# A change to a kernel

A Trainium2 kernel in Tile. Each change is traced through the code before it is run; then its result is given, and at the end why.

## The inputs

From the reference program:

~~~python
D_MODEL = 1024
BATCH = 1
SEQ = 1024
DEPTH = 2
CHUNK = 64
N_MIXERS = 2
EPS = 1e-6
RET_HEADS = 4
RET_QK_DIM = D_MODEL // RET_HEADS
RET_V_DIM = 2 * D_MODEL // RET_HEADS
RET_QK_WIDTH = RET_HEADS * RET_QK_DIM
RET_WIDTH = RET_HEADS * RET_V_DIM
ROPE_BASE = 10000.0
ATT_HEADS = 16
ATT_HEAD_DIM = 2 * D_MODEL // ATT_HEADS
ATT_WIDTH = ATT_HEADS * ATT_HEAD_DIM
LEFT_CHUNKS = 8
BAND = (LEFT_CHUNKS + 1) * CHUNK
MAX_REL = 2 * CHUNK
N_RET_LAYERS = (DEPTH + 1) // 2
N_ATT_LAYERS = DEPTH // 2
DEPTH_2 = 1
POOL_WINDOWS = (2, 4, 8, 16)
POOL_WIDTH = D_MODEL // 2
POOL_GROUP = POOL_WIDTH // len(POOL_WINDOWS)
N_HEADS = 8
QK_NOPE = 64
QK_ROPE = 32
QK_HEAD = QK_NOPE + QK_ROPE
V_HEAD = 64
ATTN_WIDTH = N_HEADS * V_HEAD
Q_LORA = D_MODEL // 4
KV_LORA = D_MODEL // 8
MIX_WIDTH = POOL_WIDTH + ATTN_WIDTH
IN_SPLITS = (POOL_WIDTH, POOL_WIDTH, Q_LORA, KV_LORA, QK_ROPE, ATTN_WIDTH)
IN_WIDTH = sum(IN_SPLITS)
ROPE_THETA = 10000.0
Q_BLOCK = 128
def setup_inputs(seed=0):
    out = dict(first_inputs(seed))
    for name, value in second_inputs(seed + 1).items():
        if name != "x":
            out[name + "_2"] = value
    return out
def setup_inputs(seed=0):
    import zlib
    import numpy as np
    out = dict(_drawn_inputs(seed))
    spreads = {}
    factors = {'att_q_g': 8.0,
     'att_k_g': 8.0,
     'att_rel_bias': 2.772,
     'ada_b_2': 6.256,
     'norm_g_2': 6.959,
     'pool_scale_2': 8.0,
     'g_q_lat_2': 8.0,
     'w_uq_2': 5.587,
     'g_kv_lat_2': 8.0,
     'g_qnorm_2': 8.0,
     'g_knorm_2': 8.0}
    for name, (base, spread) in spreads.items():
        noise = np.random.default_rng([zlib.crc32(name.encode()), seed]).standard_normal(out[name].shape)
        drawn = base * np.exp(spread * noise) if base else spread * noise
        out[name] = __import__('jax').numpy.asarray(drawn.astype(out[name].dtype))
    for name, factor in factors.items():
        out[name] = (out[name] * factor).astype(out[name].dtype)
    return out
~~~

## The kernel

This version passes the check below. Parts that the changes do not touch are left out, as marked.

~~~python
import itertools
import math
from contextlib import ExitStack
import numpy as np
import concourse.bass as bass
import concourse.tile as tile
from concourse import mybir
from concourse.masks import make_identity
from concourse._compat import with_exitstack
F32 = mybir.dt.float32
F32R = mybir.dt.float32r
I32 = mybir.dt.int32
# ... lines 13 to 15 left out
DRAM = bass.MemoryType.DRAM
PSUM = bass.MemoryType.PSUM
P = 128
S = 1024
D = 1024
NT = S // P
# ... lines 22 to 30 left out
def _split_const(v, bits, n):
    parts = []
    for _ in range(n - 1):
        e = math.floor(math.log2(abs(v)))
        q = 2.0 ** (e - bits + 1)
        part = math.floor(v / q) * q
        parts.append(part)
        v -= part
    parts.append(float(np.float32(v)))
    return parts
PI_PARTS = _split_const(TWO_PI, 8, 4)
def _shape_consts():
# ... lines 43 to 55 stand in the diff
    edge = np.ones((4, 16), np.float32)
    for gi, w in enumerate((2, 4, 8, 16)):
        for t in range(8):
            lo, hi = max(t - w // 2, 0), t + (w - w // 2)
            edge[gi, t] = w / (hi - lo)
            tt = S - 8 + t
            lo, hi = tt - w // 2, min(tt + (w - w // 2), S)
            edge[gi, 8 + t] = w / (hi - lo)
    return {"k_dec": dec, "k_inv0": inv0, "k_inv2": inv2, "k_edge": edge.reshape(1, 64)}
_CONSTS = _shape_consts()
GAMMA = [1.0 - 2.0 ** (-5.0 - h) for h in range(4)]
@with_exitstack
def trio_kernel(ctx: ExitStack, tc: tile.TileContext, a: dict, out: bass.AP):
    nc = tc.nc
    uid = [0]
    def nm(s):
        uid[0] += 1
        return f"{s}_{uid[0]}"
    hp = ctx.enter_context(tc.tile_pool(name="hp", bufs=16))
    gp = ctx.enter_context(tc.tile_pool(name="gp", bufs=1))
    pst = {}
    dp = ctx.enter_context(tc.tile_pool(name="dp", bufs=1, space=DRAM))
    PS_MAIN = {"pj": 3, "ot": 1, "b1": 2, "b2": 1}
    PS_ATT = {"ot": 1, "b1": 3, "b2": 2}
    def open_psum(cfg):
        g = tc.tile_pool(name=nm("ps"), bufs=1, space=PSUM, reuse_waits="tile")
# ... lines 82 to 84 left out
    def bank(tag="pj"):
        return pst["ps"].tile([P, 512], F32, tag=tag, name=nm(tag), bufs=pst["cfg"][tag])
    def bank2():
        return pst["ps"].tile([P, 2, 512], F32, tag="b2", name=nm("b2"), bufs=pst["cfg"]["b2"])
    open_psum(PS_MAIN)
    def f5(cols=512):
        return gp.tile([P, 512], F32, tag="f5", name=nm("f5"), bufs=6)[:, :cols]
# ... lines 92 to 98 stand in the diff
    nc.vector.memset(ones, 1.0)
    nhalf = col(8, "nhalf")
    nc.vector.memset(nhalf, -0.5)
    halfpi = col(1, "halfpi")
    nc.vector.memset(halfpi, math.pi / 2)
    def tt(eng, o, i0, i1, op):
        eng.tensor_tensor(o, i0, i1, op=op)
    def sub_lo(eng, lo, src, hi):
        return eng.tensor_tensor(lo, src, hi.bitcast(F32), op=ALU.subtract)
    def rows_to_cols(dst, dram_rows, n, raw=False):
        r = gp.tile([32, P], F32, tag="rows", name=nm("rows"), bufs=2)
        nc.sync.dma_start(r[:n], dram_rows)
        ps = bank("b1")
        nc.tensor.transpose(ps[:, :n], r[:n, :], ident[:n, :n])
        nc.vector.tensor_copy(dst, ps[:, :n])
    def rstd_of(dst, ssq, inv_n, n):
        t = small(8)
        nc.gpsimd.tensor_scalar(t[:, :n], ssq, inv_n, EPS, op0=ALU.mult, op1=ALU.add)
        nc.gpsimd.tensor_tensor(dst, t[:, :n], nhalf[:, :n], op=ALU.pow)
    def stage(shape):
        return gp.tile(shape, F32, tag="wst", name=nm("wst"), bufs=2)
    def w_tile(shape):
        return (gp.tile(shape, F32R, tag="whi", name=nm("whi"), bufs=4),
                gp.tile(shape, F32R, tag="wlo", name=nm("wlo"), bufs=4))
    def split_w(st, shape, eng=None):
# ... lines 124 to 127 left out
    def load_w(src):
        for k0 in range(0, KB, 4):
            st = stage([P, 4, 256])
# ... lines 131 to 141 left out
        for _ in g:
            pass
    def merge(ga, ta, gb, tb, rest=False):
        done_a = done_b = 0.0
        while True:
            first = done_a / ta <= done_b / tb
            c = next(ga if first else gb, None)
            if c is None:
                if not rest:
                    drain(gb if first else ga)
                return
            if first:
                done_a += c
            else:
                done_b += c
# ... lines 157 to 159 left out
    def proj_t(hT, src, done):
        bg_slot()
        wt = list(load_w(src))
        for half in range(2):
            tk = slice(half * 512, half * 512 + 512)
            ps = [bank() for _ in range(2)]
            for k0, (hi, lo) in wt:
                for cb in range(2):
                    cs = slice(cb * P, cb * P + P)
# ... lines 169 to 175 left out
    def proj_n(hT, src, done):
        bg_slot()
        wt = list(load_w(src))
        for th in range(2):
            ps = [bank().rearrange("p (t c) -> p t c", t=2) for _ in range(2)]
            for k0, (hi, lo) in wt:
                for t4 in range(4):
                    t = 4 * th + t4
                    tk = slice(t * P, t * P + P)
                    o = ps[t4 // 2][:, t4 % 2, :]
# ... lines 186 to 191 left out
                    yield 0.65
                    if k0 == KB - 2 and t % 2 == 1:
                        done(2 * th + t4 // 2, ps[t4 // 2])
    def silu_cols(c_ap, name):
# ... lines 196 to 198 left out
        nc.scalar.activation(th, cc, AF.Tanh, scale=0.5)
        cs = col(8, name + "s")
        nc.vector.scalar_tensor_tensor(cs, th, 1.0, cc, op0=ALU.add, op1=ALU.mult)
# ... lines 202 to 208 stand in the diff
            (eng or nc.sync).dma_start(st, src[:, 2 * k2:2 * k2 + 2, c0:c0 + 512])
            for i in range(2):
                k = 2 * k2 + i
                if k == 0:
                    nc.vector.tensor_scalar(acc, st[:, 0, :], cs[:, 0:1], None, op0=ALU.mult)
                else:
                    nc.vector.scalar_tensor_tensor(acc, st[:, i, :], cs[:, k:k + 1], acc, op0=ALU.mult, op1=ALU.add)
        br = (alloc() if alloc else gp.tile([P, 2, 512], F32, tag="ast", name=nm("ast"), bufs=1))[0:1, 0, :]
        nc.sync.dma_start(br, b[:, c0:c0 + 512])
        nc.vector.tensor_tensor(acc[0:1, :], acc[0:1, :], br, op=ALU.add)
        return acc
    def ada_cols(acc):
        ps = bank("b1")
        for i in range(4):
            nc.tensor.matmul(ps[:, i:i + 1], acc[:, i * P:i * P + P], ones[:, 0:1], start=True, stop=True)
        return ps
    mods = {}
    def ada_prep(l, c_ap, g_ap):
        mods[l] = dict(cs=silu_cols(c_ap, f"c{l}"), A=col(8, f"A{l}"), B=col(8, f"B{l}"), ng=col(8, f"ng{l}"))
        rows_to_cols(mods[l]["ng"], g_ap.rearrange("o (k p) -> (o k) p", p=P), 8)
    def ada_col_steps(l, w, b, alloc=None, eng=None):
        m = mods[l]
        for c in range(2):
            sl = slice(4 * c, 4 * c + 4)
            acc = ada_chunk(m["cs"], w, b, 1024 + 512 * c, alloc, eng)
# ... lines 234 to 236 left out
            acc = ada_chunk(m["cs"], w, b, 512 * c, alloc, eng)
# ... lines 238 to 240 left out
    def ada_gate_steps(l, w, b, gscale=1.0):
        g = gp.tile([P, D], F32, tag="gate", name=nm("gate"))
        mods[l]["gate"] = g
        for c in range(2):
            acc = ada_chunk(mods[l]["cs"], w, b, 2048 + 512 * c)
# ... lines 246 to 267 left out
    def norm_pair(pool, l, hT, xts, tp):
        m = mods[l]
        xns = []
        ssq = small(8)
# ... lines 272 to 275 left out
        rs = small(8)
# ... lines 277 to 293 left out
    def load_wout(src, nk, c, colscale, alloc, wt, eng=None):
        cs = slice(512 * c, 512 * c + 512)
        for kp in range(nk // 2):
            st = stage([P, 2, 512])
            nc.sync.dma_start(st, src[:, 2 * kp:2 * kp + 2, cs])
            for i in range(2):
                k = 2 * kp + i
                hi, lo = alloc(k)
                if colscale is None:
                    nc.scalar.copy(hi, st[:, i, :])
                    sub_lo(eng or nc.vector, lo, st[:, i, :], hi)
                else:
                    sc = colscale[:, k:k + 1]
                    nc.scalar.activation(hi, st[:, i, :], AF.Copy, scale=sc)
                    nc.vector.scalar_tensor_tensor(lo, st[:, i, :], sc, hi.bitcast(F32),
                                                   op0=ALU.mult, op1=ALU.subtract)
                wt.append((hi, lo))
            yield 1.0
# ... lines 312 to 314 left out
    def split_y(y, yf, n):
        nc.scalar.copy(y[:, 0], yf)
        sub_lo(nc.gpsimd if n % 2 else nc.vector, y[:, 1], yf, y[:, 0])
    def f5y():
        return f5().rearrange("p (k c) -> p k c", k=4)
# ... lines 320 to 328 stand in the diff
                nc.tensor.matmul(ps, y[:, 0, i, :], hi, start=(k == 0), stop=False)
                nc.tensor.matmul(ps, y[:, 0, i, :], lo, start=False, stop=False)
                nc.tensor.matmul(ps, y[:, 1, i, :], hi, start=False, stop=(k == nk - 1))
                if i % 2:
                    yield 1.3
        done(t, ps)
    def out_first(l, w_out, nk, ys, x_src, x_dst, colscale, env):
        wt = []
        drain(load_wout(w_out.rearrange("(k p) n -> p k n", p=P), nk, 0, colscale, hp_page, wt))
        def done(t, ps):
            rows = slice(t * P, t * P + P)
            tmp = f5()
            nc.vector.tensor_tensor(tmp, ps, mods[l]["gate"][:, 0:512], op=ALU.mult)
            xo = f5()
            nc.sync.dma_start(xo, x_src[rows, 0:512])
            nc.vector.tensor_tensor(xo, xo, tmp, op=ALU.add)
            nc.scalar.dma_start(x_dst[rows, 0:512], xo)
        for t in range(NT):
            yield from out_rows(nk, wt, ys, lambda: env["yt"](), t, done)
    def out_second(l, w_out, nk, ys, x_src, x_dst, colscale, nxt, first, env):
        cs = slice(512, 1024)
        with tc.tile_pool(name=nm("po"), bufs=1, reuse_waits="tile") as po:
            def alloc(k):
                if k < 4:
# ... lines 353 to 360 stand in the diff
            hT = alloc_hT() if nxt is not None else None
            xts = {}
            def done(t, ps):
                rows = slice(t * P, t * P + P)
                tmp = f5()
                nc.vector.tensor_tensor(tmp, ps, mods[l]["gate"][:, cs], op=ALU.mult)
                if nxt is None:
                    xo = f5()
                    nc.sync.dma_start(xo, x_src[rows, cs])
                    nc.vector.tensor_tensor(xo, xo, tmp, op=ALU.add)
                    nc.scalar.dma_start(x_dst[rows, cs], xo)
                    return
                xt = po.tile([P, D], F32, tag="xt", name=nm("xt"), bufs=2)
                nc.sync.dma_start(xt[:, :512], x_dst[rows, :512])
                nc.sync.dma_start(xt[:, 512:], x_src[rows, cs])
                nc.vector.tensor_tensor(xt[:, 512:], xt[:, 512:], tmp, op=ALU.add)
                nc.scalar.dma_start(x_dst[rows, cs], xt[:, 512:])
                xts[t] = xt
                if t % 2 == 1:
                    norm_pair(po, nxt, hT, [xts[t - 1], xts[t]], t // 2)
            for t in range(NT):
                drain(out_rows(nk, wt, ys, env["yt"], t, done))
        return hT
    def trig(ang, cos, sin, k):
        for _ in range(2):
# ... lines 386 to 389 left out
        nc.vector.tensor_scalar(ang, ang, 3.1415925, -3.1415925, op0=ALU.min, op1=ALU.max)
        nc.scalar.activation(sin, ang, AF.Sin)
        nc.scalar.activation(k, ang, AF.Abs)
# ... lines 393 to 399 stand in the diff
    hT = alloc_hT()
    with tc.tile_pool(name="l0", bufs=1, reuse_waits="tile") as lp:
        cosT = lp.tile([P, S], F32, tag="cs", name="cosT", bufs=2)
        sinT = lp.tile([P, S], F32, tag="cs", name="sinT", bufs=2)
        sg_st = [dp.tile([S, 512], F32, name=f"sg0_{h}") for h in range(4)]
        def qk_tile(dt=F32R):
            return lp.tile([P, S], dt, tag="qk", name=nm("qk"), bufs=8)
        x_tiles = []
        for t in range(NT):
            xt = qk_tile(F32)
            nc.scalar.dma_start(xt, x0[t * P:t * P + P, :])
            x_tiles.append(xt)
        m = mods[0]
        ab = lp.tile([P, 16], F32, tag="ab", name="ab")
        rows_to_cols(ab, a["ada_b"][0:1, 0:2048].rearrange("o (k p) -> (o k) p", p=P), 16)
        nc.vector.tensor_scalar(ab[:, 8:16], ab[:, 8:16], 1.0, None, op0=ALU.add)
# ... lines 416 to 422 stand in the diff
                    st = lp.tile([P, 2, 512], F32, tag="v", name=nm("ada0"), bufs=8)
                    nc.sync.dma_start(st, src[:, 2 * k2:2 * k2 + 2, c0:c0 + 512])
                    for i in range(2):
                        k = 2 * k2 + i
                        if k == 0:
                            nc.vector.tensor_scalar(acc, st[:, 0, :], m["cs"][:, 0:1], None, op0=ALU.mult)
                        else:
                            nc.vector.scalar_tensor_tensor(acc, st[:, i, :], m["cs"][:, k:k + 1], acc,
                                                           op0=ALU.mult, op1=ALU.add)
                ps = ada_cols(acc)
# ... lines 433 to 438 left out
        for tp in range(NT // 2):
            xns = x_tiles[2 * tp:2 * tp + 2]
            ssq = small(8)
            for i, xt in enumerate(xns):
                for j in range(2):
                    jk = f5()
                    nc.scalar.activation(jk, xt[:, 512 * j:512 * j + 512], AF.Square,
                                         accum_out=ssq[:, 2 * i + j:2 * i + j + 1])
# ... lines 447 to 450 left out
            rs = small(8)
# ... lines 452 to 454 left out
        def turn_x(k, q4, ps):
            for i in range(4):
                nc.tensor.transpose(ps[:, i * P:i * P + P], x_tiles[4 * q4 + i][:, k * P:k * P + P], ident)
            tmp = f5()
# ... lines 459 to 461 left out
            else:
                nc.scalar.activation(tmp, ps, AF.Identity, scale=A, bias=B)
            tk = slice(512 * q4, 512 * q4 + 512)
            nc.scalar.copy(hT[k][0][:, tk], tmp)
            return sub_lo(nc.vector if q4 or k % 2 else nc.gpsimd, hT[k][1][:, tk], tmp, hT[k][0][:, tk])
        for k in range(4):
            for q4 in range(2):
                turn_x(k, q4, bank("b1"))
        w = a["ret_w_in"][0]
        ada_prep(1, a["c"], a["norm_g"][1:2])
        bg.append(ada_col_steps(1, a["ada_w"][1], a["ada_b"][1:2]))
        bg.append(ada_gate_steps(0, a["ada_w"][0], a["ada_b"][0:1]))
        def gate_proj(h):
            for c in range(2):
                def done(tp, ps, c=c):
                    th = f5().rearrange("p (t c) -> p t c", t=2)
                    nc.scalar.activation(th, ps, AF.Tanh, scale=0.5)
                    nc.vector.scalar_tensor_tensor(th, th, 1.0, ps, op0=ALU.add, op1=ALU.mult)
                    nc.sync.dma_start(
                        sg_st[h][256 * tp:256 * tp + 256, 256 * c:256 * c + 256].rearrange("(t p) c -> p t c", p=P), th)
                yield from proj_n(hT, wcols(w, 4096 + 512 * h + 256 * c), done)
# ... lines 483 to 492 stand in the diff
                    tt(nc.vector, t4, p2, cosT[:, tk], ALU.mult)
                    tt(nc.vector, t1, t1, t2, ALU.subtract)
                    tt(nc.vector, t3, t3, t4, ALU.add)
                    for (hi, lo), src in zip(tl, (t1, t3)):
                        nc.scalar.copy(hi[:, tk], src)
                        sub_lo(nc.gpsimd, lo[:, tk], src, hi[:, tk])
                yield from proj_t(hT, wcols(w, base + 256 * h), done)
                res.append(tl)
            vt = [(lp.tile([P, 2, 512], F32R, tag="v", name=nm("vh"), bufs=8),
                   lp.tile([P, 2, 512], F32R, tag="v", name=nm("vl"), bufs=8)) for _ in range(4)]
            for c in range(2):
                cs = slice(256 * c, 256 * c + 256)
                def done(tp, ps, cs=cs):
                    nc.scalar.copy(vt[tp][0][:, :, cs], ps)
                    sub_lo(nc.vector, vt[tp][1][:, :, cs], ps, vt[tp][0][:, :, cs])
# ... lines 508 to 516 stand in the diff
                ps = bank("b1")[:, :256]
                for b, (kt, qt) in enumerate(((kk1, q1), (kk2, q2))):
                    nc.tensor.matmul(ps, kt[0][:, js], qt[0][:, qs], start=(b == 0), stop=False)
# ... lines 520 to 537 stand in the diff
                    isl = slice(P * i, P * i + P)
                    last = j == 2 * p + i
                    nc.tensor.matmul(o[:, i, :], sT[:, 0, isl], vh[:, j % 2, :], start=(j == 0), stop=False)
                    nc.tensor.matmul(o[:, i, :], sT[:, 0, isl], vl[:, j % 2, :], start=False, stop=False)
# ... lines 542 to 552 stand in the diff
                    sg = f5()
                    nc.sync.dma_start(sg, sg_st[h][t * P:t * P + P, :])
                    nc.vector.scalar_tensor_tensor(sg, o[:, i, :], rs[:, i:i + 1], sg, op0=ALU.mult, op1=ALU.mult)
                    res_.append((t, sg))
                return res_
            def store(t, sg):
# ... lines 559 to 568 stand in the diff
                if n < len(seq):
                    p, j = seq[n]
                    live[p, j] = score(p, j)
# ... lines 572 to 579 stand in the diff
                    if pend:
                        store(*pend.pop(0))
                        yield 0.45
                    if j == 2 * p + 1:
                        pend += norm(p, outs[p])
            for x_ in pend:
                store(*x_)
                yield 0.45
        def gate_done(h, c):
            def done(tp, ps):
                th = f5().rearrange("p (t c) -> p t c", t=2)
                nc.scalar.activation(th, ps, AF.Tanh, scale=0.5)
                nc.vector.scalar_tensor_tensor(th, th, 1.0, ps, op0=ALU.add, op1=ALU.mult)
                nc.sync.dma_start(
                    sg_st[h][256 * tp:256 * tp + 256, 256 * c:256 * c + 256].rearrange("(t p) c -> p t c", p=P), th)
            return done
        def first_gate():
            wt = load_w(wcols(w, 4096))
            ps = [bank().rearrange("p (t c) -> p t c", t=2) for _ in range(3)]
            ps.append(bank("ot").rearrange("p (t c) -> p t c", t=2))
            for kp in range(2):
# ... lines 601 to 603 left out
                else:
                    for k in range(4, 8):
                        for q4 in range(2):
                            last = turn_x(k, q4, bank("b1"))
                for tp in range(4):
                    for k0, (hi, lo) in w2:
                        for i in range(2):
                            tk = slice((2 * tp + i) * P, (2 * tp + i) * P + P)
# ... lines 612 to 626 left out
        posi = lp.tile([P, S], I32, tag="v", name="posi", bufs=8)
        nc.sync.dma_start(posi, a["positions"].partition_broadcast(P))
        ang = lp.tile([P, S], F32, tag="v", name="ang", bufs=8)
        kk = lp.tile([P, S], F32, tag="v", name="kk", bufs=8)
# ... lines 631 to 639 stand in the diff
        pc2 = col(8, "pc2")
        nc.vector.tensor_copy(pc2, ps[:, :8])
        inv2 = col(16, "inv2")
        nc.sync.dma_start(inv2, a["k_inv2"].partition_broadcast(P))
        ang2 = f5(128).rearrange("p (t c) -> p t c", t=NT)
        k2 = f5(128).rearrange("p (t c) -> p t c", t=NT)
        nc.vector.tensor_tensor(ang2, pc2.unsqueeze(2).to_broadcast([P, NT, 16]),
                                inv2.unsqueeze(1).to_broadcast([P, NT, 16]), op=ALU.mult)
# ... lines 648 to 650 left out
        rows_to_cols(gn, a["ret_gn_g"].rearrange("o (k p) -> (o k) p", p=P), 16)
        nc.vector.tensor_scalar(gn, gn, 0.5, None, op0=ALU.mult)
        res = []
        drain(qkv_proj(0, res))
# ... lines 655 to 666 stand in the diff
                for _ in range(6):
                    next(ret)
                merge(ret, 32.0, first, 32.0, rest=True)
                drain(ret)
    hT = out_second(*po_args, 1, first, env)
    w = a["att_w_in"][0]
    rbd = dp.tile([16, P, 768], F32, name="rbd")
    rb1 = dp.tile([16, 768], F32, name="rb1")
    with tc.tile_pool(name="l1", bufs=1, reuse_waits="tile") as lp:
# ... lines 676 to 684 left out
        rows = gp.tile([32, P], F32, tag="rows", name=nm("rows"), bufs=2)
        nc.sync.dma_start(rows[0:1], a["att_q_g"])
        nc.sync.dma_start(rows[1:2], a["att_k_g"])
        ps = bank("b1")
        nc.tensor.transpose(ps[:, :2], rows[:2], ident[:2, :2])
# ... lines 690 to 694 left out
        bg.append(ada_col_steps(2, a["ada_w_2"][0], a["ada_b_2"]))
        bg.append(ada_gate_steps(1, a["ada_w"][1], a["ada_b"][1:2], 0.5))
        def head_proj(h, res):
            hc = slice(h * P, h * P + P)
            tl = [(lp.tile([P, S], F32R, tag="qk", name=nm("qk"), bufs=8),
                   lp.tile([P, S], F32R, tag="qk", name=nm("qk"), bufs=8)) for _ in range(2)]
            def done_qk(tp, ps):
                ssq = small(8)
                jk = f5()
                for i in range(2):
                    for s_ in range(2):
                        nc.scalar.activation(jk[:, :P], ps[:, i, s_ * P:s_ * P + P], AF.Square,
                                             accum_out=ssq[:, 2 * i + s_:2 * i + s_ + 1])
                rs = small(8)
# ... lines 709 to 731 left out
            vh = lp.tile([P, NT, P], F32R, tag="v", name=nm("vh"), bufs=4)
            vl = lp.tile([P, NT, P], F32R, tag="v", name=nm("vl"), bufs=4)
# ... lines 734 to 765 left out
        def attention(h, res):
# ... lines 767 to 774 left out
            def score(t):
                j0 = max(0, t - 4)
                n_k = (t + 1 - j0) * P
                ts_ = slice(t * P, t * P + P)
# ... lines 779 to 786 left out
                st = lp.tile([P, 640], F32, tag="s", name=nm("s"), bufs=4)
# ... lines 788 to 795 left out
                nc.scalar.activation(st[:, :n_k], st[:, :n_k], AF.Exp, scale=-1.0, bias=mx[:, 0:1],
                                     accum_out=sm[:, 0:1])
# ... lines 798 to 803 left out
            def turn(p, g):
                js = keys(p)
                pp = bank("b1").rearrange("p (j t c) -> p j t c", j=2, t=2)
                for u in range(2):
                    j = js[2 * g + u]
                    for i in range(2):
                        st, j0 = probs[2 * p + i]
                        if j0 <= j <= 2 * p + i:
                            nc.tensor.transpose(pp[:, u, i, :], st[:, (j - j0) * P:(j - j0) * P + P], ident)
                        else:
                            nc.vector.memset(pp[:, u, i, :], 0.0)
                pT = lp.tile([P, 2, 2, 256], F32R, tag="pT", name=nm("pT"), bufs=3)
                ppf = pp.rearrange("p j t c -> p j (t c)")
                nc.scalar.copy(pT[:, 0], ppf)
                sub_lo(nc.vector, pT[:, 1], ppf, pT[:, 0])
                tr[p, g] = pT
            def value(p, g):
                js = keys(p)
                if g == 0:
                    acc_o[p] = bank("ot")[:, :256]
                ot, pT = acc_o[p], tr.pop((p, g))
                for u in range(2):
                    j = js[2 * g + u]
                    first, last = j == js[0], j == js[-1]
                    nc.tensor.matmul(ot, vh[:, j, :], pT[:, 0, u, :], start=first, stop=False)
# ... lines 829 to 838 stand in the diff
                if o_[0] == "S":
                    score(int(o_[1]))
                    yield 0.8
                elif o_[0] == "T":
                    turn(int(o_[1]), int(o_[2]))
                    yield 0.45
                else:
                    value(int(o_[1]), int(o_[2]))
                    yield 0.65
        res = []
        drain(head_proj(0, res))
        for h in range(16):
            if h < 14:
                nres = []
                merge(attention(h, res), 16.5, head_proj(h + 1, nres), 44.5)
                res = nres
            elif h == 14:
                nres = []
                att = attention(h, res)
                merge(att, 9.0, head_proj(h + 1, nres), 44.5, rest=True)
# ... lines 859 to 865 stand in the diff
                att = attention(h, res)
                merge(att, 16.5, first, 16.5, rest=True)
                drain(att)
    hT = out_second(*po_args, 2, first, env)
    w = a["w_in_2"][0]
    sg2d = dp.tile([512, S], F32, name="sg2d")
    with tc.tile_pool(name="l2", bufs=1, reuse_waits="tile") as lp:
        glat = col(3, "glat")
        rows = gp.tile([32, P], F32, tag="rows", name=nm("rows"), bufs=2)
        nc.sync.dma_start(rows[0:2], a["g_q_lat_2"].rearrange("o (k p) -> (o k) p", p=P))
        nc.sync.dma_start(rows[2:3], a["g_kv_lat_2"])
        ps = bank("b1")
        nc.tensor.transpose(ps[:, :3], rows[:3], ident[:3, :3])
# ... lines 879 to 892 stand in the diff
        nc.tensor.transpose(ps[:96, :2], grow, ident[:2, :2])
        gc2 = col(2, "gc2")
        nc.vector.tensor_copy(gc2[:96], ps[:96, :2])
# ... lines 896 to 898 left out
        def gain_tab(name, tab, which, c0):
            g_ = lp.tile([P, NT, 16], F32, tag=name, name=name)
            nc.vector.tensor_tensor(g_, tab, gqk[:, which, c0:c0 + 16].unsqueeze(1).to_broadcast([P, NT, 16]),
# ... lines 902 to 905 left out
        latT = [(lp.tile([P, S], F32R, tag="lat", name=nm("lat"), bufs=6),
                 lp.tile([P, S], F32R, tag="lat", name=nm("lat"), bufs=6)) for _ in range(3)]
        kr = lp.tile([P, NT, 32], F32, tag="kr", name="kr")
        kss = lp.tile([P, NT], F32, tag="kss", name="kss")
        for part, c0 in enumerate((1024, 1280)):
            def done(tp, ps, part=part):
                tk = slice(256 * tp, 256 * tp + 256)
                ssq = small(8)
                jk = f5()
                wd = 256 if part == 0 else 128
                for i in range(2):
                    nc.scalar.activation(jk[:, :wd], ps[:, i, :wd], AF.Square, accum_out=ssq[:, i:i + 1])
                    if part == 1:
                        t = 2 * tp + i
                        nc.scalar.activation(jk[:, 128:160], ps[:, i, 128:160], AF.Square, accum_out=kss[:, t:t + 1])
                rs = small(8)
                rstd_of(rs[:, :2], ssq[:, :2], 1.0 / wd, 2)
                ln = f5().rearrange("p (t c) -> p t c", t=2)
                for i in range(2):
                    nc.vector.tensor_scalar(ln[:, i, :wd], ps[:, i, :wd], rs[:, i:i + 1], None, op0=ALU.mult)
                if part == 1:
                    nc.vector.tensor_copy(kr[:, 2 * tp:2 * tp + 2, :], ps[:, :, 128:160])
                pt = bank("b1").rearrange("p (b t c) -> p b t c", b=2, t=2)
                for b in range(wd // P):
                    for i in range(2):
                        nc.tensor.transpose(pt[:, b, i, :], ln[:, i, b * P:b * P + P], ident)
                for b in range(wd // P):
                    hi, lo = latT[2 * part + b]
                    sc = glat[:, 2 * part + b:2 * part + b + 1]
                    src = pt[:, b].rearrange("p t c -> p (t c)")
                    nc.scalar.activation(hi[:, tk], src, AF.Copy, scale=sc)
                    nc.vector.scalar_tensor_tensor(lo[:, tk], src, sc, hi[:, tk].bitcast(F32),
                                                   op0=ALU.mult, op1=ALU.subtract)
            drain(proj_n(hT, wcols(w, c0), done))
# ... lines 940 to 951 left out
        def second_stage(g):
            st = stage([P, 2, 384])
# ... lines 954 to 957 left out
            st = stage([P, 512])
# ... lines 959 to 969 left out
                o = lp.tile([96, 2, 4, P], F32R, tag="t2", name=nm("t2"), bufs=3)
# ... lines 971 to 978 left out
            for t in range(NT):
# ... lines 980 to 999 left out
                ssq = small(8)
# ... lines 1001 to 1005 left out
                rs = small(8)
# ... lines 1007 to 1035 left out
        def gate_attn(c):
            def done(half, pg):
                for cb in range(2):
                    ps = pg[cb]
                    th = f5()
                    nc.scalar.activation(th, ps, AF.Tanh, scale=0.5)
                    nc.vector.scalar_tensor_tensor(th, th, 1.0, ps, op0=ALU.add, op1=ALU.mult)
                    r0 = 256 * c + 128 * cb
                    nc.sync.dma_start(sg2d[r0:r0 + P, 512 * half:512 * half + 512], th)
            yield from proj_t(hT, wcols(w, 1440 + 256 * c), done)
        merge(chain(gate_attn(0), gate_attn(1)), 41.5, chain(second_stage(0), second_stage(1)), 40.0)
        for c in range(2):
# ... lines 1048 to 1053 left out
            def done(half, pu, us=us):
                for cb in range(2):
                    nc.scalar.copy(us[cb][:, 8 + 512 * half:8 + 512 * half + 512], pu[cb])
            drain(proj_t(hT, wcols(w, 256 * c), done))
# ... lines 1058 to 1093 left out
            def done(half, pg, c=c, pooled=pooled):
                tk = slice(512 * half, 512 * half + 512)
                for cb in range(2):
                    gi = 2 * c + cb
                    ps = pg[cb]
                    th = f5()
                    nc.scalar.activation(th, ps, AF.Tanh, scale=0.5)
                    nc.vector.scalar_tensor_tensor(th, th, 1.0, ps, op0=ALU.add, op1=ALU.mult)
                    nc.gpsimd.tensor_tensor(th, th, pooled[cb][:, tk], op=ALU.mult)
                    for i in range(4):
                        nc.sync.dma_start(ys[2][4 * half + i][:, gi, :], th[:, P * i:P * i + P])
            drain(proj_t(hT, wcols(w, 512 + 256 * c), done))
# ... lines 1106 to 1108 left out
        def load_head(h):
            g, hh = divmod(h, 4)
            qk = []
# ... lines 1112 to 1149 left out
        def turn(n, j2):
            pp = bank("b1").rearrange("p (j t c) -> p j t c", j=2, t=2)
# ... lines 1152 to 1160 left out
        def value(n, j2):
            h, p = divmod(n, 4)
            _, vv, sg = heads[h]
# ... lines 1164 to 1179 left out
            yf = f5(256)
# ... lines 1181 to 1217 left out
        def final_rows():
# ... lines 1219 to 1221 left out
            def loads(t):
# ... lines 1223 to 1225 left out
                yf = stage([P, 8, P])
                chained(yf[:, 0:n_k, :], ys[2][t][:, 0:n_k, :])
                for k4 in range(2):
                    y.append(lp.tile([P, 2, 4, P], F32R, tag=("v", "t2")[k4], name=nm("yt"), bufs=(2, 3)[k4]))
# ... lines 1230 to 1236 left out
            for t in range(NT):
                y, yf, xo, whole = nxt
# ... lines 1239 to 1244 left out
                for c, k in order:
# ... lines 1246 to 1256 left out
                    if k == 7:
                        cs = slice(512 * c, 512 * c + 512)
# ... lines 1259 to 1272 left out
        merge(att, 180.0, chain((10.0 for _ in range(5)), w0), 60.0)
# ... lines 1274 to 1302 left out
~~~

## The check

Each version is built for the chip and then run in the instruction-level simulator with its race detector on. The run must end, and the outputs must be finite and agree with the reference within bounds. A version can fail by a data race, a semaphore race, a deadlock, NaN or inf, wrong values, a read of memory that it has not written, or a refusal by the build. The simulator fills memory that was never written with NaN and refuses most reads of bytes that still belong to an earlier tile. Tile gives a tile its slot at its first write; tiles of one tag take their slots in the order in which the code first writes them, while other ready work may be reordered; a deadlock over slots is found when the kernel is built. The race detector takes semaphore waits and drains, with what follows from them, as order. Queue order serves between TensorE's matmuls and transposes, except in the row-tile case below; on another engine it does not order a compute instruction's write after an earlier compute instruction's read, whatever the distance. It also counts as data races, when nothing orders them, two engines on one PSUM bank and 32-partition quadrant, reads included; two matmuls from different row tiles of one tiling mode into one bank and quadrant; and two Pool instructions in which different Q7 cores both read or both write the same 16 partitions, the cores being counted from each operand's start partition. A wait on an engine's compute instruction covers its earlier compute instructions. Most reads of SBUF or PSUM bytes last written under another tensor's name are refused, padding included.

## Change 1, to the kernel above

~~~diff
--- before.py
+++ after.py
@@ -43,13 +43,13 @@
     gam = 1.0 - 2.0 ** (-5.0 - np.arange(4, dtype=np.float64))
     j = np.arange(P)[:, None]
     i = np.arange(P)[None, :]
-    dec = np.zeros((4, P, 3, P), np.float32)
+    dec = np.zeros((4, P, 2 * P + 8), np.float32)
     for h in range(4):
-        for d in range(3):
-            m = gam[h] ** np.abs(P * d + i - j)
-            if d == 0:
-                m = m * ((j // 64) <= (i // 64))
-            dec[h, :, d, :] = m / 16.0
+        dec[h, :, :P] = gam[h] ** (np.abs(i - j) - i) * ((j // 64) <= (i // 64)) / 16.0
+        dec[h, :, P:2 * P] = gam[h] ** (0 * i - j) / 16.0
+        for t in range(4):
+            dec[h, :, 2 * P + t] = gam[h] ** (512 - P * t - np.arange(P)) / 16.0
+            dec[h, :, 2 * P + 4 + t] = gam[h] ** (P * t + np.arange(P))
     f0 = np.power(10000.0, np.arange(0, 256, 2) / 256).astype(np.float32)
     inv0 = (np.float32(1.0) / f0).astype(np.float32).reshape(P, 1)
     inv2 = np.power(10000.0, -np.arange(0, 32, 2) / 32).astype(np.float32).reshape(1, 16)
@@ -92,7 +92,7 @@
     def col(n, name):
         return gp.tile([P, n], F32, tag=name, name=nm(name))
     def small(n, tag="sml"):
-        return gp.tile([P, n], F32, tag=tag, name=nm(tag), bufs=8)
+        return gp.tile([P, n], F32, tag=tag, name=nm(tag), bufs=8 if tag == "sml" else 6)
     ident = gp.tile([P, P], F32, tag="ident", name="ident")
     make_identity(nc, ident)
     ones = gp.tile([P, P], F32, tag="ones", name="ones")
@@ -202,7 +202,7 @@
         nc.vector.tensor_scalar(cs, cs, 0.5, None, op0=ALU.mult)
         return cs
     def ada_chunk(cs, w, b, c0, alloc=None, eng=None):
-        acc = gp.tile([P, 512], F32, tag="acc", name=nm("acc"), bufs=2)
+        acc = gp.tile([P, 512], F32, tag="acc", name=nm("acc"), bufs=1)
         src = w.rearrange("(k p) n -> p k n", p=P)
         for k2 in range(4):
             st = alloc() if alloc else gp.tile([P, 2, 512], F32, tag="ast", name=nm("ast"), bufs=1)
@@ -320,9 +320,8 @@
     def out_rows(nk, wt, ys, ytile, t, done):
         ps = bank()
         for k4 in range(nk // 4):
-            yf, y = ytile()
-            nc.sync.dma_start(yf, ys[t][:, 4 * k4:4 * k4 + 4, :])
-            split_y(y, yf, k4)
+            y = ytile()
+            nc.sync.dma_start(y.bitcast(F32), ys[t][:, :, 4 * k4:4 * k4 + 4, :])
             for i in range(4):
                 k = 4 * k4 + i
                 hi, lo = wt[k]
@@ -353,8 +352,7 @@
                     return w_tile([P, 512])
                 t = po.tile([P, 2, 512], F32R, tag="ow", name=nm("ow"), bufs=12)
                 return t[:, 0, :], t[:, 1, :]
-            env["yt"] = lambda: (po.tile([P, 4, P], F32, tag="yf", name=nm("yf"), bufs=4),
-                                 po.tile([P, 2, 4, P], F32R, tag="yt", name=nm("yt"), bufs=4))
+            env["yt"] = lambda: po.tile([P, 2, 4, P], F32R, tag="yt", name=nm("yt"), bufs=6)
             wt = []
             load = load_wout(w_out.rearrange("(k p) n -> p k n", p=P), nk, 1, colscale, alloc, wt)
             merge(first, env["left"], load, float(nk // 2))
@@ -393,7 +391,7 @@
         nc.scalar.activation(cos, k, AF.Sin, scale=-1.0, bias=halfpi[:, 0:1])
     x0 = a["x"][0]
     xs = [dp.tile([S, D], F32, name=f"xs{i}") for i in range(2)]
-    ys = [[dp.tile([P, nk, P], F32, name=f"ys{l}_{t}") for t in range(NT)] for l, nk in enumerate((16, 16, 8))]
+    ys = [[dp.tile([P, 2, 16, P] if l < 2 else [P, 8, P], F32, name=f"ys{l}_{t}") for t in range(NT)] for l in range(3)]
     ada_prep(0, a["c"], a["norm_g"][0:1])
     cos2 = gp.tile([P, NT, 16], F32, tag="cos2", name="cos2")
     sin2 = gp.tile([P, NT, 16], F32, tag="sin2", name="sin2")
@@ -416,7 +414,7 @@
         def ada_part(c):
             sl = slice(4 * c, 4 * c + 4)
             for c0 in (1024, 0):
-                acc = gp.tile([P, 512], F32, tag="acc", name=nm("acc"), bufs=2)
+                acc = lp.tile([P, 512], F32, tag="sT", name=nm("acc"), bufs=4)
                 src = a["ada_w"][0].rearrange("(k p) n -> p k n", p=P)
                 c0 += 512 * c
                 for k2 in range(4):
@@ -483,10 +481,14 @@
         def qkv_proj(h, res):
             for base in (0, 1024):
                 tl = [(qk_tile(), qk_tile()) for _ in range(2)]
-                def done(half, pp):
+                if base:
+                    raw = lp.tile([P, 2, 512], F32, tag="yo", name=nm("raw"), bufs=1)
+                    res.append(raw)
+                def done(half, pp, base=base):
                     tk = slice(512 * half, 512 * half + 512)
                     p1, p2 = pp
-                    t1, t2, t3, t4 = f5(), f5(), f5(), f5()
+                    t1, t3 = (raw[:, 0, :], raw[:, 1, :]) if base and not half else (f5(), f5())
+                    t2, t4 = f5(), f5()
                     tt(nc.vector, t1, p1, cosT[:, tk], ALU.mult)
                     tt(nc.vector, t3, p1, sinT[:, tk], ALU.mult)
                     tt(nc.vector, t2, p2, sinT[:, tk], ALU.mult)
@@ -508,9 +510,26 @@
                 yield from proj_n(hT, wcols(w, 2048 + 512 * h + 256 * c), done)
             res.append(vt)
         def retention(h, res):
-            dec = lp.tile([P, 3, P], F32, tag="dec", name=nm("dec"))
+            dec = lp.tile([P, 2 * P + 8], F32, tag="dec", name=nm("dec"))
             nc.sync.dma_start(dec, a["k_dec"][h])
-            (q1, q2), (kk1, kk2), vt = res
+            (q1, q2), raw, (kk1, kk2), vt = res
+            def turn_k(j):
+                ps = bank("b1")
+                for b in range(2):
+                    nc.tensor.transpose(ps[:, b * P:b * P + P], raw[:, b, j * P:j * P + P], ident)
+                kT = lp.tile([P, 2, 256], F32R, tag="sT", name=nm("kT"), bufs=4)
+                sc = dec[:, 2 * P + j:2 * P + j + 1]
+                nc.scalar.activation(kT[:, 0, :], ps[:, :256], AF.Copy, scale=sc)
+                nc.vector.scalar_tensor_tensor(kT[:, 1, :], ps[:, :256], sc, kT[:, 0, :].bitcast(F32),
+                                               op0=ALU.mult, op1=ALU.subtract)
+                return kT
+            def grow_state(j, kT, o):
+                vh, vl = vt[j // 2]
+                for b in range(2):
+                    bs = slice(P * b, P * b + P)
+                    nc.tensor.matmul(o[:, b, :], kT[:, 0, bs], vh[:, j % 2, :], start=(j == 0), stop=False)
+                    nc.tensor.matmul(o[:, b, :], kT[:, 0, bs], vl[:, j % 2, :], start=False, stop=False)
+                    nc.tensor.matmul(o[:, b, :], kT[:, 1, bs], vh[:, j % 2, :], start=False, stop=(j == 3))
             def score(p, j):
                 qs = slice(256 * p, 256 * p + 256)
                 js = slice(P * j, P * j + P)
@@ -520,18 +539,25 @@
                     nc.tensor.matmul(ps, kt[0][:, js], qt[1][:, qs], start=False, stop=False)
                     nc.tensor.matmul(ps, kt[1][:, js], qt[0][:, qs], start=False, stop=(b == 1))
                 i0 = 1 if j == 2 * p + 1 else 0
+                sT = lp.tile([P, 2, 256], F32R, tag="sT", name=nm("sT"), bufs=4)
+                st = f5(256)
+                f = GAMMA[h] ** (-P * (j % 4))
                 cs = slice(P * i0, 256)
-                st = f5(256)
-                d0 = 2 * p + i0 - j
-                f = 1.0 if d0 < 2 else GAMMA[h] ** (P * (d0 - 1))
-                d1 = min(d0, 1)
-                nc.vector.scalar_tensor_tensor(st[:, cs], ps[:, cs], f,
-                                               dec[:, d1:d1 + 2 - i0, :].rearrange("p a b -> p (a b)"),
-                                               op0=ALU.mult, op1=ALU.mult)
-                sT = lp.tile([P, 2, 256], F32R, tag="sT", name=nm("sT"), bufs=4)
+                if 2 * p <= j:
+                    nc.vector.scalar_tensor_tensor(st[:, cs], ps[:, cs], f, dec[:, :256 - P * i0],
+                                                   op0=ALU.mult, op1=ALU.mult)
+                else:
+                    nc.vector.tensor_scalar(st, ps, dec[:, P:P + 1], f, op0=ALU.mult, op1=ALU.mult)
                 nc.scalar.copy(sT[:, 0, cs], st[:, cs])
                 sub_lo(nc.gpsimd, sT[:, 1, cs], st[:, cs], sT[:, 0, cs])
                 return sT, i0
+            def inter(p, o, sth, stl):
+                for i in range(2):
+                    ts_ = slice(256 * p + P * i, 256 * p + P * i + P)
+                    for b, qt in enumerate((q1, q2)):
+                        nc.tensor.matmul(o[:, i, :], qt[0][:, ts_], sth[:, b, :], start=(b == 0), stop=False)
+                        nc.tensor.matmul(o[:, i, :], qt[0][:, ts_], stl[:, b, :], start=False, stop=False)
+                        nc.tensor.matmul(o[:, i, :], qt[1][:, ts_], sth[:, b, :], start=False, stop=False)
             def value(p, j, sT, i0, o):
                 vh, vl = vt[j // 2]
                 for i in range(i0, 2):
@@ -542,11 +568,13 @@
                     nc.tensor.matmul(o[:, i, :], sT[:, 1, isl], vh[:, j % 2, :], start=False, stop=last)
             def norm(p, o):
                 ssq = small(8)
+                out_dec = dec[:, 2 * P + 4 + 2 * (p % 2):2 * P + 6 + 2 * (p % 2)]
                 for i in range(2):
                     jk = f5()
-                    nc.scalar.activation(jk, o[:, i, :], AF.Square, accum_out=ssq[:, i:i + 1])
+                    nc.scalar.activation(jk, o[:, i, :], AF.Square, scale=out_dec[:, i:i + 1], accum_out=ssq[:, i:i + 1])
                 rs = small(8)
                 rstd_of(rs[:, :2], ssq[:, :2], 1.0 / 512, 2)
+                nc.gpsimd.tensor_tensor(rs[:, :2], rs[:, :2], out_dec, op=ALU.mult)
                 res_ = []
                 for i in range(2):
                     t = 2 * p + i
@@ -559,10 +587,26 @@
                 ps = bank("ot")
                 for b in range(4):
                     nc.tensor.transpose(ps[:, b * P:b * P + P], sg[:, b * P:b * P + P], ident)
-                yo = lp.tile([P, 4, P], F32, tag="yo", name=nm("yo"), bufs=2)
-                nc.scalar.copy(yo.rearrange("p k c -> p (k c)"), ps)
-                (nc.scalar if h == 3 else nc.sync).dma_start(ys[0][t][:, 4 * h:4 * h + 4, :], yo)
-            seq = [(p, j) for p in range(4) for j in range(2 * p + 2)]
+                yo = lp.tile([P, 2, 512], F32R, tag="yo", name=nm("yo"), bufs=1)
+                nc.scalar.copy(yo[:, 0, :], ps)
+                sub_lo(nc.vector, yo[:, 1, :], ps, yo[:, 0, :])
+                (nc.scalar if h == 3 else nc.sync).dma_start(
+                    ys[0][t][:, :, 4 * h:4 * h + 4, :],
+                    yo.bitcast(F32).rearrange("p a (k c) -> p a k c", k=4))
+            kTs = []
+            for j in range(4):
+                kTs.append(turn_k(j))
+                yield 0.25
+            state = bank2()
+            for j in range(4):
+                grow_state(j, kTs[j], state)
+                yield 1.3
+            sth = lp.tile([P, 2, 512], F32R, tag="st", name=nm("sth"), bufs=2)
+            stl = lp.tile([P, 2, 512], F32R, tag="st", name=nm("stl"), bufs=2)
+            for b in range(2):
+                nc.scalar.copy(sth[:, b, :], state[:, b, :])
+                sub_lo(nc.vector, stl[:, b, :], state[:, b, :], sth[:, b, :])
+            seq = [(p, j) for p in range(4) for j in range(p // 2 * 4, 2 * p + 2)]
             live, outs, pend = {}, {}, []
             lag = 2
             for n in range(len(seq) + lag):
@@ -572,8 +616,11 @@
                     yield 0.65
                 if n >= lag:
                     p, j = seq[n - lag]
-                    if j == 0:
+                    if j % 4 == 0:
                         outs[p] = bank2()
+                        if p > 1:
+                            inter(p, outs[p], sth, stl)
+                            yield 2.6
                     sT, i0 = live.pop((p, j))
                     value(p, j, sT, i0, outs[p])
                     yield 1.3 if i0 == 0 else 0.65
@@ -631,9 +678,9 @@
         nc.vector.tensor_copy(ang, posi)
         nc.vector.tensor_scalar(ang, ang, inv0[:, 0:1], None, op0=ALU.mult)
         trig(ang, cosT, sinT, kk)
-        pi2 = lp.tile([8, P], I32, tag="pi2", name="pi2")
+        pi2 = lp.tile([8, P], I32, tag="v", name="pi2", bufs=8)
         nc.sync.dma_start(pi2, a["positions_2"].rearrange("o (t p) -> (o t) p", p=P))
-        pf2 = lp.tile([8, P], F32, tag="pf2", name="pf2")
+        pf2 = lp.tile([8, P], F32, tag="v", name="pf2", bufs=8)
         nc.vector.tensor_copy(pf2, pi2)
         ps = bank("b1")
         nc.tensor.transpose(ps[:, :8], pf2, ident[:8, :8])
@@ -655,12 +702,12 @@
         for h in range(4):
             if h < 3:
                 nres = []
-                merge(retention(h, res), 36.0, gate_proj(h + 1), 41.5)
+                merge(retention(h, res), 32.0, gate_proj(h + 1), 41.5)
                 drain(qkv_proj(h + 1, nres))
                 res = nres
             else:
                 bg_flush()
-                env = {"left": 50.0, "yt": lambda: (f5y(), lp.tile([P, 2, 4, P], F32R, tag="cs", name=nm("yt"), bufs=2))}
+                env = {"left": 50.0, "yt": lambda: lp.tile([P, 2, 4, P], F32R, tag="cs", name=nm("yt"), bufs=2)}
                 po_args = (0, a["ret_w_out"][0], 16, ys[0], x0, xs[0], gn)
                 first = out_first(*po_args, env)
                 ret = retention(h, res)
@@ -829,10 +876,13 @@
                     nc.tensor.matmul(ot, vh[:, j, :], pT[:, 1, u, :], start=False, stop=False)
                     nc.tensor.matmul(ot, vl[:, j, :], pT[:, 0, u, :], start=False, stop=last)
                 if 2 * g + 2 == len(js):
-                    yf = lp.tile([P, 256], F32, tag="yo", name=nm("yo"), bufs=3)
+                    yf = f5(256)
                     nc.vector.tensor_tensor(yf, ot, sgt[:, 256 * p:256 * p + 256], op=ALU.mult)
+                    yo = lp.tile([P, 2, 256], F32R, tag="yo", name=nm("yo"), bufs=2)
+                    nc.scalar.copy(yo[:, 0, :], yf)
+                    sub_lo(nc.gpsimd, yo[:, 1, :], yf, yo[:, 0, :])
                     for i in range(2):
-                        nc.sync.dma_start(ys[1][2 * p + i][:, h, :], yf[:, P * i:P * i + P])
+                        (nc.scalar if h > 13 else nc.sync).dma_start(ys[1][2 * p + i][:, :, h, :], yo[:, :, P * i:P * i + P].bitcast(F32))
             order = ("S0 S1 S2 T00 S3 V00 T10 S4 T11 V10 S5 V11 T20 S6 T21 V20 S7 T22 V21 V22 "
                      "T30 T31 V30 T32 V31 V32").split()
             for o_ in order:
@@ -859,7 +909,7 @@
                 res = nres
             else:
                 bg_flush()
-                env = {"left": 60.0, "yt": lambda: (f5y(), lp.tile([P, 2, 4, P], F32R, tag="qk", name=nm("yt"), bufs=8))}
+                env = {"left": 60.0, "yt": lambda: lp.tile([P, 2, 4, P], F32R, tag="qk", name=nm("yt"), bufs=8)}
                 po_args = (1, a["att_w_out"][0], 16, ys[1], xs[0], xs[1], None)
                 first = out_first(*po_args, env)
                 drain(att)
@@ -879,14 +929,14 @@
         nc.vector.tensor_copy(glat, ps[:, :3])
         psc = col(4, "psc")
         rows_to_cols(psc, a["pool_scale_2"].rearrange("o (k p) -> (o k) p", p=P), 4)
-        gqk = gp.tile([P, 2, 96], F32, tag="gqk", name="gqk")
+        gqk = lp.tile([P, 2, 96], F32, tag="gqk", name="gqk")
         nc.sync.dma_start(gqk[:, 0, :], a["g_qnorm_2"].partition_broadcast(P))
         nc.sync.dma_start(gqk[:, 1, :], a["g_knorm_2"].partition_broadcast(P))
-        edge = gp.tile([P, 64], F32, tag="edge", name="edge")
+        edge = lp.tile([P, 64], F32, tag="edge", name="edge")
         nc.sync.dma_start(edge, a["k_edge"].partition_broadcast(P))
         bg.append(ada_gate_steps(2, a["ada_w_2"][0], a["ada_b_2"], 0.5))
         sc2 = 96.0 ** -0.5
-        grow = gp.tile([2, 96], F32, tag="grow", name="grow")
+        grow = lp.tile([2, 96], F32, tag="grow", name="grow")
         nc.sync.dma_start(grow[0:1], a["g_qnorm_2"])
         nc.sync.dma_start(grow[1:2], a["g_knorm_2"])
         ps = bank("b1")
~~~

### Trace

1. The hunks in order.
   - `_shape_consts`: `dec` becomes [4,128,264], holding a diagonal block, a key column block, 4 key-decay columns and 4 output-decay columns.
   - `small`: tags other than "sml" drop to 6 bufs.
   - `ada_chunk`: tag "acc" drops to 1 buf.
   - `out_rows`: `yf` and `split_y` go; a DMA writes `y` through an F32 view.
   - `out_second`: "yt" goes to 6 bufs and "yf" goes.
   - `ys`: layers 0 and 1 become [P,2,16,P].
   - `ada_part`: `acc` moves to `lp` tag "sT".
   - `qkv_proj`: `raw` under tag "yo".
   - `retention`: `turn_k`, `grow_state`, a state in `bank2`, `inter`, a shorter `seq`, `yo` with 1 buf, decay in `norm`.
   - `pi2`, `pf2`: moved to tag "v".
   - Head loop: weight 36 becomes 32; `yt` lambdas return one tile.
   - Layer 1: `value` writes a split `yo`.
   - Layer 2: `gqk`, `edge`, `grow` move to `lp`.

2. Is the decay algebra right? Take query 128T+i and key 128j+m, with T and j in the same group of four. The wanted power is 128(T-j)+i-m. `norm` applies 128(T%4)+i through `out_dec`; `f = GAMMA[h] ** (-P * (j % 4))` and the column γ^-m supply the rest. On the diagonal |i-m|-i plus i gives |i-m|, with the 64-row mask. For p=2 and 3, the state keys carry 512-128j-m; adding the output power gives 512+128(T-4)+i-128j-m, which is the distance. Slices: j=2p takes `dec[:, :256]` (diagonal, then column block); j=2p+1 takes `dec[:, :128]` against `ps[:, 128:256]`. The widths agree, and at h=0 γ^-512 is about 1e7, which fp32 holds.

3. Are the PSUM groups well started? `grow_state` starts at j=0 in bank b and stops at j=3, with b=0 and b=1 in separate banks. For p=2, `inter` starts each `o[:, i, :]` at b=0, and `value` then has `start=(j == 0)` with j=4, so false. The stop falls at j=2p+i. For p=0 and 1, j=0 starts. "b2" has one slot: `state` is read by the `sth`/`stl` lines before `outs[0] = bank2()` is written, and `norm` emits all its reads of `outs[p]` before the next `bank2()` is written. No fault there.

4. Who writes `raw`, and can "yo" with one slot jam? In half 0 of the base-1024 pass, `t1` and `t3` are `raw[:, 0, :]` and `raw[:, 1, :]`, each 512 wide, written by VectorE. `turn_k` reads j=0..3, columns 0..511, so every byte read has been written. For base 0, `base and not half` is false before `raw` is touched. `merge(retention(h, res), 32.0, ...)` without `rest` finishes both generators before `qkv_proj(h + 1, nres)`, so the next `raw` follows every `yo` store of the old head. The appended order q, raw, k, v matches the unpacking line.

5. New operands. `turn_k` reads PSUM on ScalarE and VectorE, with `sc` as a [P,1] scalar in SBUF. The GpSimd multiply of `rs` by `out_dec` is SBUF only. The `yo` stores and `y` loads view F32R as F32 on both sides, so no DMA cast arises; the Trainium skill's DMA page allows casts from GpSimd only. The loaded bits were rounded when `yo` was written. Shapes [P,2,4,P] match at both ends in layer 0, and [P,2,P] in layer 1.

6. `acc` with 1 buf: the consumers around `ada_col_steps` are partly left out, so whether a yield separates `acc` from its reader is unseen. The 6-buf `small` tags are likewise unseen.

7. `ys[0]` is passed through DRAM during head 3. Are its stores emitted before its loads? Tile can order a load behind a store only if the store comes first in the code. The unchanged driver after `ret = retention(h, res)` is `for _ in range(6): next(ret)`, then `merge(ret, 32.0, first, 32.0, rest=True)`. The retention generator now begins with eight new yields, so the six advances need a recount.

8. Before the change the six yields were 0.65, 0.65, 0.65, 1.3, 0.65, 0.65: scores n=0..3 and values (0,0) and (0,1). The next resume ran `norm(0)`, and `store(0)` came after 0.65+1.3 = 1.95 of merge cost.

9. After the change the six advances consume four `turn_k` yields of 0.25 and the first two `grow_state` yields. Inside the merge `ret` still has:
   - two `grow_state` yields, 2.6;
   - n=0 and n=1, 0.65 each, reaching 3.9;
   - n=2, 0.65+1.3, reaching 5.85;
   - n=3, 0.65+0.65, reaching 7.15, after which the next resume runs `norm(0)`;
   - n=4, 0.65+1.3, reaching 9.1.

   Only the resume at done_a = 9.1 runs `store(*pend.pop(0))` for t=0.

10. The consumer: `out_first` loads its weights, then `out_rows` for t=0 with nk=16. Each k4 has two `yield 1.3`. The seventh resume, at done_b = 7.8, enters k4=3 and issues `nc.sync.dma_start(y.bitcast(F32), ys[t][:, :, 4 * k4:4 * k4 + 4, :])`, that is columns 12..15 of `ys[0][0]`. Those columns are head 3's, since `store` writes `4 * h:4 * h + 4` with h=3.

11. Merge around that point, under `done_a / ta <= done_b / tb` with equal weights. At done_b = 7.8 `ret` advances 7.15 → 7.8, and then on to 9.1 if 7.8 counts as equal. With done_a = 9.1 `first` must go, and it issues the k4=3 load. If rounding makes done_a slightly larger at 7.8, `first` goes even sooner. Either way `store(0)` comes later, as it needs done_b to reach about 9.1.

12. What does the load see? Columns 0..11 of `ys[0][0]` were stored by heads 0 to 2. Columns 12..15 have no earlier writer: `ys[0][0]` is a DRAM tile of its own, and head 3's `store` is its only writer there. The load therefore has no producer to wait on, and the later store is only ordered behind it as an overwrite. So the load reads unwritten bytes, which the simulator fills with NaN. The order is fixed while the code is traced, so it holds on every schedule.

13. Remaining places. In layer 1, `att` keeps its yield sequence, and `yo` adds no yields. `gqk`, `edge` and `grow` are written by DMA in the same l2 scope before use. `pi2` and `pf2` fill their 8 partitions before the transpose reads them.

14. Weighing: the certain fault is the row-0 load of head 3's columns of `ys[0][0]` ahead of its store. The unseen `acc` and `small` users are only possible faults. The forecast is a read of never-written DRAM; its NaN would be the visible trace, with the unwritten read as the first event.

Verdict before the run: it reads memory that it has not written, or goes out of bounds (chance of passing: 6 in 100).

### Result

The version produced NaN or inf.

~~~text
NonfiniteError: ys0_0_79 has 131072 nan elements, 100%
~~~

## Trying a fix

Steps 9 to 12 found this fault. The 131072 elements in the message for `ys0_0_79` are 128 * 2 * 4 * 128, the k4=3 read of `ys[0][0]`. Only that row is early; the repair tried here advances `ret` past its eight new yields.

~~~diff
--- before.py
+++ after.py
@@ -712,5 +712,5 @@
                 first = out_first(*po_args, env)
                 ret = retention(h, res)
-                for _ in range(6):
+                for _ in range(14):
                     next(ret)
                 merge(ret, 32.0, first, 32.0, rest=True)
~~~

Fourteen advances restore the old starting point, after `value` (0,1). Stores of rows 0 to 3 then come at done_a 1.95, 4.35, 12.6 and 14.35, while the k4=3 loads come at done_b 7.8, 18.2, 28.6 and later; rows 4 to 7 are stored by 24.6. No tile is added. The remaining risk is a fault hidden by the NaN: the new F32R loads or the decay's precision. Chance of passing: 80 in 100.

The patched version passed the check.

The run confirms that fourteen advances cure the fault: the store of row 0 is now traced before its k4=3 load. Fourteen advances are more than were needed: by the same count, eight advances in all put the store of row 0 at done_a 6.5, before the load at done_b 7.8, though that version was not run. It also shows none of the feared hidden faults on these inputs, though the patched version was not run on a chip. No part of the change is given up; only the merging of the last eight of those advances with `out_first` is lost. No other printed place needs the same repair.

## Why change 1 failed

Tile orders a load behind a store only when the store is traced first; a load traced before the store that fills its bytes does not wait for that store. The rule comes from step 7, the code and the stated NaN fill. Before the change `retention` had no leading yields, so six advances were enough. On a chip (not run) the load would bring whatever that DRAM holds.

The trace in hindsight. Steps 8 to 12 decided it, and they hold when recounted: 2.6 + 1.3 + 1.95 + 1.3 + 1.95 = 9.1 and 6 × 1.3 = 7.8. The check reported the unwritten read as a nonfinite value, the visible trace that step 14 foresaw. Step 6 left the users of `acc` and `small` open; a deadlock over slots is found when the kernel is built, and the changed version, with the same buffer counts, had already got past the build.

To carry over. When yields are added to a generator ahead of its stores, or their weights change, recount every fixed number of `next` calls that drives it, and compare where a DRAM store and the other generator's load of the same columns fall in the merge.
